# A change to a kernel

A Trainium2 kernel in raw Bass. Each change is traced through the code before it is run; then its result is given, and at the end why.

## The inputs

From the reference program:

~~~python
D_MODEL = 1024
BATCH = 1
SEQ = 256
DEPTH = 2
HEAD_DIM = 64
N_HEADS = 4
BRANCH_WIDTH = N_HEADS * HEAD_DIM
N_BRANCHES = 4
Q_BLOCK = 128
RMS_EPS = 1e-6
DSW_PATTERNS = ((128, 1), (512, 4), (2048, 16))
MLA_Q_RANK = 192
MLA_KV_RANK = 128
MLA_NOPE_DIM = 64
MLA_ROPE_DIM = 32
MLA_V_DIM = 64
ROPE_THETA = 10000.0
NSA_CMP_BLOCK = 32
NSA_CMP_STRIDE = 16
NSA_CMP_HIDDEN = 128
NSA_SEL_BLOCK = 64
NSA_TOP_N = 16
NSA_WINDOW = 512
NSA_KV_DIM = 64
NSA_FORCE_SCORE = 1e9
N_ALIBI_HEADS = 8
D_IN = sum(w for _, w in IN_SPLITS)
N_MIXERS = 2
N_ATTN_LAYERS = (DEPTH + 1) // 2
N_RWKV_LAYERS = DEPTH // 2
DA_HEADS = 8
DA_HEAD_DIM = D_MODEL // (2 * DA_HEADS)
DA_QBLOCK = 128
RMS_EPS_2 = 1e-5
RW_HEAD = 64
RW_HEADS = D_MODEL // RW_HEAD
RW_DECAY_LORA = max(32, int(round(1.8 * D_MODEL ** 0.5 / 32)) * 32)
RW_AAA_LORA = max(32, int(round(1.8 * D_MODEL ** 0.5 / 32)) * 32)
RW_MV_LORA = max(32, int(round(1.3 * D_MODEL ** 0.5 / 32)) * 32)
RW_GN_EPS = 64e-5
MOE_GROUPS = 4
def setup_inputs(seed=0):
    out = dict(first_inputs(seed))
    for name, value in second_inputs(seed + 1).items():
        if name != "x":
            out[name + "_2"] = value
    return out
def setup_inputs(seed=0):
    import zlib
    import numpy as np
    out = dict(_drawn_inputs(seed))
    spreads = {}
    factors = {'mla_q_norm': 7.563,
     'mla_kv_norm': 4.418,
     'nsa_b1': 8.0,
     'nsa_b2': 6.786,
     'b_merge': 8.0,
     'attn_subln_g_2': 6.259,
     'rw_w1_2': 8.0,
     'rw_w2_2': 8.0,
     'rw_a0_2': 5.66,
     'rw_k_k_2': 8.0,
     'rw_k_a_2': 7.034,
     'rw_lnx_g_2': 22.492,
     'rw_lnx_b_2': 24.318,
     'moe_rg_b_2': 8.0,
     'moe_re_b_2': 8.0}
    for name, (base, spread) in spreads.items():
        noise = np.random.default_rng([zlib.crc32(name.encode()), seed]).standard_normal(out[name].shape)
        drawn = base * np.exp(spread * noise) if base else spread * noise
        out[name] = __import__('jax').numpy.asarray(drawn.astype(out[name].dtype))
    for name, factor in factors.items():
        out[name] = (out[name] * factor).astype(out[name].dtype)
    return out
~~~

## The kernel

This version passes the check below. Parts that the changes do not touch are left out, as marked.

~~~python
import math
from contextlib import ExitStack
import numpy as np
import concourse.bass as bass
from concourse import mybir
F = mybir.dt.float32
ALU = mybir.AluOpType
ACT = mybir.ActivationFunctionType
AX = mybir.AxisListType.X
ADD, SUB, MUL, MAX, MIN = ALU.add, ALU.subtract, ALU.mult, ALU.max, ALU.min
P = 128
S = 256
D = 1024
NT = 2
KT = 8
# ... lines 16 to 24 left out
def tables():
    s = 2.0 ** -(np.arange(8) + 1.0)
    sl_a, sl_c = s[0::2], s[1::2]
    t = np.arange(S)
# ... lines 29 to 36 left out
        for tt in range(NT):
# ... lines 38 to 40 left out
    per_tile("bc", np.stack([np.where(dist >= 0, -sl_c[h] * dist, NEG) for h in HORD]))
    per_tile("cz", np.stack([causal] * 4))
    dc = t[:, None] - (np.arange(15) * 16 + 31)[None, :]
    cmp_b = np.full((NT, P, 4, 32), NEG)
    for u, h in enumerate(HORD):
        b = np.where(dc >= 0, -sl_c[h] * dc, NEG)
        cmp_b[:, :, u, :15] = b.reshape(NT, P, 15)
    for tt in range(NT):
        out[f"cm{tt}"] = cmp_b[tt].reshape(P, 128)
    strict = (t[:, None] < t[None, :]).astype(np.float64)
    out["st0"] = strict[:P, :]
    out["st1"] = strict[P:, P:]
    inv = 10000.0 ** (-np.arange(16) / 16.0)
    ang = (t[:, None] * inv[None, :]).reshape(NT, P, 16)
    for name, f in (("cos", np.cos), ("sin", np.sin)):
        v = f(ang).transpose(1, 0, 2)
        v = np.repeat(v[:, :, None, :], 4, axis=2).reshape(P, 8, 16)
        out[name] = np.concatenate([v, v], axis=1).reshape(P, 256)
    out["idn"] = np.eye(P)
# ... lines 60 to 66 stand in the diff
    out["mle"] = (a <= b).astype(float)
    out["m16"] = ((a < b) & (a // 16 == b // 16)).astype(float)
    out["n16"] = ((a > b) & (a // 16 == b // 16)).astype(float)
    out["m32"] = ((a < b) & (a // 16 != b // 16) & (a // 32 == b // 32)).astype(float)
    out["n32"] = ((a > b) & (a // 16 != b // 16) & (a // 32 == b // 32)).astype(float)
    out["m64"] = ((a < b) & (a // 32 != b // 32)).astype(float)
    out["n64"] = ((a > b) & (a // 32 != b // 32)).astype(float)
    out["mgt"] = (a > b).astype(float)
    out["i64"] = (a == b).astype(float)
    out["iog"] = np.tile(np.arange(4.0), (P, 1))
    out["ios"] = np.tile(np.arange(64.0), (P, 1))
    out["ioe"] = np.tile(np.arange(32.0), (P, 1))
    out["rst"] = np.tile((np.arange(S) % 64 != 0).astype(float), (P, 1))
    return {k: np.ascontiguousarray(v, np.float32) for k, v in out.items()}
FIRST_TABLES = ("ba0", "ba1", "bc0", "bc1", "cm0", "cm1", "st0", "cos", "sin", "upp")
class Queue:
    def __init__(self, name, sem, chained):
        self.name, self.sem, self.chained = name, sem, chained
        self.items, self.n, self.first = [], 0, []
    def add(self, fn, waits=(), inc=1, chain=None):
        waits = list(waits) + self.first
        self.first = []
        if (self.chained if chain is None else chain) and self.n:
            waits.append((self.sem, self.n))
        self.items.append((fn, waits, self.sem if inc else None, 1))
        self.n += 1 if inc else 0
        return (self.sem, self.n)
    def dma(self, out, in_, sem, waits=()):
        self.items.append((lambda e: e.dma_start(out, in_), list(waits) + self.first, sem, 16))
        self.first = []
    def last(self):
        return (self.sem, self.n)
    def ago(self, k):
        return (self.sem, self.n - k)
    def wait_for(self, eng, waits, seen):
        for w in waits:
            w = w() if callable(w) else w
            if w is None:
                continue
            s, v = w
            if v > seen.get(id(s), 0) and not (s is self.sem and not self.chained):
                eng.wait_ge(s, v)
                seen[id(s)] = v
    def split(self, flag, waits):
        self.outer, self.n0 = self.items, self.n
# ... lines 112 to 114 left out
    def other(self):
        self.yes, self.n1 = self.items, self.n
        self.items, self.n = [], self.n0
    def join(self):
        assert self.n == self.n1, (self.name, self.n - self.n0, self.n1 - self.n0)
        self.outer.append((self.fl[0], self.fl[1], (self.yes, self.items), None))
        self.items = self.outer
    def emit(self, eng, items=None, seen=None):
        seen = {} if seen is None else seen
        for fn, waits, sem, by in self.items if items is None else items:
            self.wait_for(eng, waits, seen)
            if by is None:
# ... lines 127 to 135 left out
            if sem is not None:
                ins.then_inc(sem, by)
class Chunk:
    def __init__(self, ap, tok):
        self.ap, self.tok, self.free = ap, tok, None
def program(nc, T, out, stop=None, dump=None):
    tabs = tables()
    with ExitStack() as ctx:
# ... lines 144 to 147 left out
        V = Queue("vector", sem("sv"), True)
        A = Queue("scalar", sem("sa"), True)
        G = Queue("gpsimd", sem("sg"), True)
        M = Queue("tensor", sem("sm"), False)
# ... lines 152 to 154 left out
        pfree = [[] for _ in range(4)]
        pnext = [0]
        def ps():
            i = pnext[0] % 4
            pnext[0] += 1
            return i, psum[i]
        def tt(q, o, a, b, op, *w, **k):
            return q.add(lambda e: e.tensor_tensor(o, a, b, op), w, **k)
        def ts(q, o, a, s1, s2, op0, op1, *w, **k):
            if op1 is None:
                return q.add(lambda e: e.tensor_scalar(o, a, s1, None, op0), w, **k)
            return q.add(lambda e: e.tensor_scalar(o, a, s1, s2, op0, op1), w, **k)
        def stt(o, a, s, b, op0, op1, *w, **k):
            return V.add(lambda e: e.scalar_tensor_tensor(out=o, in0=a, scalar=s, in1=b, op0=op0, op1=op1), w, **k)
        def red(o, a, op, *w, **k):
            return V.add(lambda e: e.tensor_reduce(o, a, AX, op), w, **k)
        def rec(o, a, *w, **k):
            return V.add(lambda e: e.reciprocal(o, a), w, **k)
        def cp(q, o, a, *w, **k):
            if q is A:
                return q.add(lambda e: e.activation(o, a, ACT.Copy), w, **k)
            return q.add(lambda e: e.tensor_copy(o, a), w, **k)
        def act(o, a, f, *w, bias=None, scale=1.0, acc=None, **k):
            kw = {"scale": scale}
            if bias is not None:
                kw["bias"] = bias
            if acc is not None:
                kw["accum_out"] = acc
            return A.add(lambda e: e.activation(o, a, f, **kw), w, **k)
        def ms(q, o, v, *w):
            return q.add(lambda e: e.memset(o, v), w)
        def mm(lst, *w):
            tok = None
            for n, (o, l, r, s0, s1) in enumerate(lst):
                end = n == len(lst) - 1
                tok = M.add(lambda e, o=o, l=l, r=r, s0=s0, s1=s1:
                            e.matmul(o, l, r, start=s0, stop=s1, skip_group_check=True),
                            w if n == 0 else (), inc=1 if end else 0)
            return tok
# ... lines 194 to 200 left out
        def barrier():
            toks = [q.last() for q in queues if q.n and q is not W]
            for q in (V, A, G, M):
                q.first += [t for t in toks if t[0] is not q.sem]
# ... lines 205 to 219 left out
        def load(*parts):
# ... lines 221 to 223 left out
            for j, (dst, src) in enumerate(parts):
                waits = []
                if j == 0 and old is not None:
                    waits = old if isinstance(old, list) else [lambda: old.free]
                W.dma(dst(ring[k]), src, rsem[k], waits)
# ... lines 229 to 235 left out
        def load_cols(ap, c0, w):
            c = load((cols(w, ap.shape[0] // P), wsrc(ap, c0, w)))
            c.v = c.ap[:, 0:ap.shape[0] // P * w].rearrange("p (k n) -> p k n", n=w)
            return c
        x = sb("x", 2 * D).rearrange("p (t d) -> p t d", t=NT)
        hb = sb("hb", 2 * D).rearrange("p (t d) -> p t d", t=NT)
        hT = sb("hT", 2 * D).rearrange("p (k s) -> p k s", k=KT)
        mT = sb("mT", 2 * D).rearrange("p (k s) -> p k s", k=KT)
# ... lines 244 to 246 left out
        def carve(w):
            a = arena[:, apos[0]:apos[0] + w]
            apos[0] += w
            assert apos[0] <= 21900, apos[0]
            return a
        s_c, s_f = sem("s_c"), sem("s_f")
        nload = {id(s_c): 0, id(s_f): 0}
        def start_load(dst, src, s=s_f):
            A.dma(dst, src, s)
            nload[id(s)] += 16
        tab = {}
# ... lines 258 to 266 left out
        vec = sb("vec", T["vecs"].shape[1])
        row = sb("row", T["rows"].shape[1])
        rw36 = sb("rw36", 2 * KT * 36).rearrange("p (l k n) -> p l k n", l=2, k=KT)
        lnr = [sb(f"lnr{i}", 2 * D).rearrange("p (a d) -> p a d", a=2) for i in range(1)]
# ... lines 271 to 282 left out
        A.first.append((rsem[1], 16))
# ... lines 284 to 308 left out
        VO, RO = vec_layout(), row_layout()
        def vcol(name, k=0, parts=slice(0, P)):
            o = VO[name] + k
            return vec[parts, o:o + 1]
# ... lines 313 to 346 left out
        def proj_T(lhs, rhs, nk, outs, *w):
            lst = []
            for o, c in outs:
                for k in range(nk):
                    lst.append((o, lhs[:, k, c], rhs[:, k, :], k == 0, k == nk - 1))
            return mm(lst, *w)
        def proj_tok(lhs, rhs, nk, o, c, *w):
            lst = []
            for t in range(NT):
                for k in range(nk):
                    lst.append((o[t], lhs[:, k, t * P:(t + 1) * P], rhs[:, k, c], k == 0, k == nk - 1))
            return mm(lst, *w)
# ... lines 359 to 361 left out
        def two(p, w):
            return p.rearrange("p (a n) -> p a n", a=2)[:, :, 0:w]
# ... lines 364 to 376 left out
        def exps4(t, mx, SL, guard):
            sm = sml(4)
            p4 = Pb[t][:, 0:4 * SL].rearrange("p (u n) -> p u n", u=4)
# ... lines 380 to 388 left out
        def attn4(score, scale, bias, vals, dst, fill, *w):
            got = {}
# ... lines 391 to 395 left out
            for t in (1, 0):
                p4, ri, tok = got[t]
# ... lines 398 to 425 left out
        def first_layer(l):
# ... lines 427 to 432 left out
            kT = carve(512).rearrange("p (j s) -> p j s", j=2)
# ... lines 434 to 460 left out
            def score_qk(q, k, t):
                SL = P * (t + 1)
# ... lines 463 to 467 left out
            def merge_gate(b, half, dst):
                c = load_cols(T["w_merge"][l, b], 512 * half, 512)
                def step(m):
# ... lines 471 to 475 left out
                    for n in range(2):
                        k = 2 * m + n
                        act(dst[:, k * 256:(k + 1) * 256], p[:, n * 256:(n + 1) * 256], ACT.Sigmoid, tok,
                            bias=vcol("bm", 32 * l + 8 * b + 4 * half + k))
# ... lines 480 to 482 left out
            def fill():
                b, half = gates_left.pop(0)
                step = merge_gate(b, half, sgates[b][:, 1024 * half:1024 * half + 1024])
# ... lines 486 to 510 left out
            barrier()
# ... lines 512 to 516 left out
            rT = carve(256).rearrange("p (k s) -> p k s", k=1)
# ... lines 518 to 554 left out
            e2 = cp(A, kT, p[:, 512:1024].rearrange("p (j s) -> p j s", j=2))
# ... lines 556 to 575 left out
            t1 = tmp[:, 0:256].rearrange("p (u n) -> p u n", u=16)
            x1, x2 = qk[:, :, 0:16], qk[:, :, 16:32]
# ... lines 578 to 594 left out
            def score_b(t):
                SL = P * (t + 1)
# ... lines 597 to 608 left out
            barrier()
# ... lines 610 to 621 left out
            blk = carve(480).rearrange("p (q n) -> p q n", q=32)
# ... lines 623 to 688 left out
            got = {}
# ... lines 690 to 697 left out
            for t in (1, 0):
                p4, ri, tok = got[t]
# ... lines 700 to 710 left out
            o4 = ob.rearrange("p t (h n) -> p (t h) n", h=4)
# ... lines 712 to 723 left out
            barrier()
# ... lines 725 to 763 left out
            i2, p2 = ps()
            tok = mm(lst, V.last(), *pfree[i])
            tok2 = mm([(p2[:, 0:512], tab["upp"], sp[1], True, True)], *pfree[i2])
# ... lines 767 to 787 left out
            for b in range(4):
                cb = load_cols(T["w_branch"][l, b], 0, D)
                for half in range(2):
                    i2, p2 = ps()
                    tok2 = proj_T(cb.v, yT[b], 2, [(p2[:, n * 256:(n + 1) * 256], slice((4 * half + n) * P, (4 * half + n + 1) * P))
                                                   for n in range(4)], cb.tok, A.last(), *pfree[i2])
                    cb.free = M.last()
                    if b < 3:
                        sg = sgates[b][:, 1024 * half:1024 * half + 1024]
                    else:
                        sg = sg3[half]
# ... lines 799 to 803 left out
                if b == 0:
                    sg3 = [tmp, Pb[1]]
                    for half in range(2):
                        step = merge_gate(3, half, sg3[half])
# ... lines 808 to 818 left out
            barrier()
# ... lines 820 to 849 left out
        def diff_attention():
            apos[0] = 0
            qT = carve(2048).rearrange("p (h s) -> p h s", h=8)
            kT = carve(2048).rearrange("p (h s) -> p h s", h=8)
# ... lines 854 to 881 left out
            for n in range(2):
                c = load_cols(wq, 2048 + 512 * n, 512)
                i, p = ps()
                o3 = p.rearrange("p (t n) -> p t n", t=NT)
# ... lines 886 to 890 left out
            def score(g, t):
                SL = P * (t + 1)
# ... lines 893 to 898 left out
            def front(g, t):
                SL = P * (t + 1)
                mx = scores4(t, score(g, t), SL, 0.125, tab[f"cz{t}"], False, *toks)
                return exps4(t, mx, SL, False)
            def back(g, t, p4, ri, tok):
                SL = P * (t + 1)
# ... lines 905 to 926 left out
            got = {}
# ... lines 928 to 942 left out
        def out_proj(w, srcT, lni, *wt):
# ... lines 944 to 953 left out
            barrier()
        def route(l, gates, sel):
# ... lines 956 to 992 left out
            e2 = carve(64).rearrange("p (t n) -> p t n", t=NT)
# ... lines 994 to 1007 left out
        def moe(l, lni):
# ... lines 1009 to 1021 left out
            sg = [carve(256).rearrange("p (k n) -> p k n", k=4) for _ in range(2)]
# ... lines 1023 to 1046 left out
            barrier()
            pg, pt = psum[2], psum[3]
            oh4, og4 = (a.rearrange("p (t e n) -> p t e n", t=NT, e=2) for a in (oh, og))
            def places(pr, *w):
                pr = min(pr, E // 2 - 1)
                e2 = slice(2 * pr, 2 * pr + 2)
                tt(V, oh4, bc(pos[:, :, e2].unsqueeze(3), [P, 2, 2, CAP]),
                   bc(tab["ios"].unsqueeze(1).unsqueeze(1), [P, 2, 2, CAP]), ALU.is_equal, *w)
                tt(V, og4, oh4, bc(gates[:, :, e2].unsqueeze(3), [P, 2, 2, CAP]), MUL)
            def gather(pr, buf, buf2, *w):
# ... lines 1057 to 1059 left out
                tok2 = tr([(buf2[:, t * P:(t + 1) * P], og[:, t * P:(t + 1) * P], idn) for t in range(NT)])
# ... lines 1061 to 1063 left out
                cp(A, ogT[pr % 2], buf2[:, 0:256], tok2)
                places(pr + 1, tok2)
            places(0)
            gather(0, psum[0], psum[1], V.last())
            for pr in range(E // 2):
                gu_c, dn_c = [], []
                for a in range(2):
                    wg = T["moe_w_gu_2"][l, 2 * pr + a]
                    gu_c.append([load_cols(wg, 0, 512), load_cols(wg, 512, 512)])
                for a in range(2):
                    dn_c.append(load_cols(T["moe_w_down_2"][l, 2 * pr + a], 0, D))
# ... lines 1075 to 1080 left out
                for a in range(2):
                    c0, c1 = gu_c[a]
                    lst = [(dst[:, n * 256:(n + 1) * 256], c.v[:, k, n * P:(n + 1) * P], hT[:, k, :], k == 0, k == KT - 1)
                           for dst, c in ((pg, c0), (pt, c1)) for n in range(4) for k in range(KT)]
                    tok = mm(lst, c0.tok, c1.tok, v_hid, a_all)
                    act(dsg, pg, ACT.Sigmoid, tok, V.last())
# ... lines 1087 to 1091 left out
                for a in range(2):
                    h3 = hid[a].rearrange("p (k s) -> p k s", k=4)
                    for t in range(NT):
# ... lines 1095 to 1097 left out
                        stt(acc[:, t, :], psum[t], gates[:, t, 2 * pr + a:2 * pr + a + 1], acc[:, t, :], MUL, ADD, tok)
                for _ in range(2):
                    mm([(pg[0:1, 0:1], idn[:, 0:1], idn[:, 0:1], True, True)], V.last())
                for _ in range(4):
                    act(pad[0:1], tab["one"][0:1, 0:1], ACT.Copy)
# ... lines 1103 to 1105 left out
                for a in range(2):
                    c0, c1 = gu_c[a]
                    o = pg[:, 512 * a:512 * a + 512]
                    lst = [(o[64 * m:64 * m + 64, :], xp[:, k, a * CAP:(a + 1) * CAP], c.v[:, k, :], k == 0, k == KT - 1)
                           for k in range(KT) for m, c in enumerate((c0, c1))]
# ... lines 1111 to 1115 left out
                for a in range(2):
                    o = psum[0][:, 512 * a:512 * a + 512]
                    tok = tr([(o[:, k * P:(k + 1) * P], gu[a][:, k * P:(k + 1) * P], idn) for k in range(4)], a_gu, v_all)
                    o4 = o.rearrange("p (k n) -> p k n", k=4)
                    act(sg[a], o4[:, :, 0:64], ACT.Sigmoid, tok)
                    tt(V, sg[a], sg[a], o4[:, :, 0:64], MUL, A.last())
                    tt(V, hs_[a], sg[a], o4[:, :, 64:128], MUL)
                v_hs = V.last()
                for n in range(2):
                    h = slice(n * 512, (n + 1) * 512)
# ... lines 1126 to 1128 left out
                for n in range(2):
                    h = slice(n * 512, (n + 1) * 512)
# ... lines 1131 to 1136 left out
                for a in range(2):
                    for c in gu_c[a]:
                        c.free = (M.sem, m0 + 1 + a)
                    dn_c[a].free = M.last()
            give_back()
            for k in range(4):
                pfree[k] = [V.last(), A.last()]
            dmp(f"moe{l}", acc)
            layer_norm(lambda t: acc[:, t, :], lni)
            barrier()
        def rwkv():
            apos[0] = 0
            def big():
                return carve(2048).rearrange("p (k s) -> p k s", k=KT)
            def flat(a):
                return a.rearrange("p k s -> p (k s)")
            rT, kT, kk, aT, Lc = (big() for _ in range(5))
            vt = carve(2048).rearrange("p (t n) -> p t n", t=NT)
            gt = carve(2048).rearrange("p (t n) -> p t n", t=NT)
            bon = carve(32).rearrange("p (t h) -> p t h", t=NT)
# ... lines 1157 to 1271 stand in the diff
            def half_of(a, c):
                return a.rearrange("p (u c n) -> p c u n", c=2, n=64)[64 * c:64 * c + 64, c]
            def rows_of(a, c):
                return u3(a)[64 * c:64 * c + 64]
# ... lines 1276 to 1295 stand in the diff
            ms(V, stb, 0.0)
            def mask(k, parts=slice(0, P)):
                return bc(tab[k][parts].unsqueeze(1), [parts.stop - parts.start, 16, 64])
            def spread(q, dst, src, t, *w):
                d5 = dst.rearrange("p (k c a n) -> p a k c n", k=KT, c=2, a=2)
                for hh in range(2):
                    h = slice(64 * hh, 64 * hh + 64)
                    tok = cp(q, d5[h, hh], src[h, :, t * P:(t + 1) * P].rearrange("p k (c n) -> p k c n", c=2), *w)
                return tok
            def pair(dst, lhs, rhs, t, m, *w):
                i, p = ps()
                r4 = rhs.rearrange("p (k c n) -> p k c n", k=KT, c=2)
                tok = mm([(p[64 * c:64 * c + 64, k * P:(k + 1) * P], lhs[:, k, t * P + 64 * c:t * P + 64 * c + 64],
                           r4[:, k, c, :], True, True) for k in range(KT) for c in range(2)], *w, *pfree[i])
                pfree[i] = [tt(V, u3(dst), u3(p), mask(m), MUL, tok)]
                return tok
            free = [zero] * 4
            place = (dict(a=0, b=2, r=1), dict(a=3, b=0, r=2))
            for t in range(NT):
                d, pl = B[t], place[t]
                ta = spread(A, bd[pl["a"]], aa, t, free[pl["a"]])
                tb = spread(A, bd[pl["b"]], bT, t, free[pl["b"]])
                t_r = spread(V, bd[pl["r"]], rT, t, free[pl["r"]])
                pair(d["N"], bT, bd[pl["a"]], t, "mlt", ta)
                free[pl["a"]] = pair(d["ak"], kT, bd[pl["a"]], t, "mlt")
                free[pl["b"]] = pair(d["D"], aa, bd[pl["b"]], t, "mgt", tb)
                pair(d["rb"], bT, bd[pl["r"]], t, "mle", t_r)
                free[pl["r"]] = pair(d["rk"], kT, bd[pl["r"]], t, "mle")
            for t in range(NT):
                d = B[t]
                d["nb"], d["db"] = (bd[1], bd[3]) if t == 0 else (bd[0], bd[2])
                fr = (free[1], free[3]) if t == 0 else (free[0], free[2])
                for src, dst, one, m, big_, f in ((d["N"], d["n"], d["Y"], "m16", d["nb"], fr[0]),
                                                  (d["D"], d["d"], d["X"], "n16", d["db"], fr[1])):
                    tok = tt(V, u3(dst), u3(src), mask(m), MUL)
                    for c in range(2):
                        tok2 = cp(A, half_of(big_, c), rows_of(dst, c), tok, f)
# ... lines 1333 to 1386 stand in the diff
                    for c in range(2):
                        h = slice(64 * c, 64 * c + 64)
# ... lines 1389 to 1416 stand in the diff
                for src, dst in ((bT, d["btok"]), (kT, d["ktok"])):
                    i, p = ps()
                    tok = tr([(p[:, k * P:(k + 1) * P], src[:, k, t * P:(t + 1) * P], idn) for k in range(KT)],
                             V.last(), A.last(), *pfree[i])
                    pfree[i] = [cp(A, dst, p, tok)]
            def blk_(a, c, u):
                return a[64 * c:64 * c + 64, u * 64:(u + 1) * 64]
            for t in range(NT):
                d = B[t]
                i, p = ps()
                tok = mm([(blk_(p, c, u), blk_(d["ak"], c, u), blk_(vt[:, t, :], c, u), True, True)
                          for u in range(16) for c in range(2)], V.last(), *pfree[i])
                pfree[i] = [cp(V, d["mv"], p, tok)]
            barrier()
            s3 = stb.rearrange("p (k a n) -> p k a n", k=KT, a=2)
            for t in range(NT):
                d, v_, y = B[t], vt[:, t, :], hb[:, t, :]
                mv, U = d["mv"], d["U"]
                for c in range(2):
                    rows = slice(64 * c, 64 * c + 64)
                    tk = slice(t * P + 64 * c, t * P + 64 * c + 64)
# ... lines 1438 to 1440 left out
                    i2, p2 = ps()
                    tok2 = mm([(p2[rows, k * P:(k + 1) * P], rT[:, k, tk], stb[:, k * P:(k + 1) * P], True, True)
                               for k in range(KT)], *pfree[i2])
                    pfree[i] = [tt(V, mv[rows], mv[rows], p[rows], ADD, tok)]
                    v_mv = V.last()
                    pfree[i2] = [cp(A, y[rows], p2[rows], tok2)]
                    i, p = ps()
                    tok = mm([(blk_(p, c, u), blk_(d["Y"], c, u), blk_(mv, c, u), True, True) for u in range(16)],
                             v_mv, *pfree[i])
                    pfree[i] = [cp(V, U[rows], p[rows], tok)]
                    i2, p2 = ps()
                    lst2 = []
                    for u in range(16):
                        k, hh = u // 2, u % 2
                        o = p2[64 * hh:64 * hh + 64, k * 64:(k + 1) * 64]
                        lst2.append((o, blk_(d["btok"], c, u), blk_(U, c, u), True, False))
                        lst2.append((o, blk_(d["ktok"], c, u), blk_(v_, c, u), False, True))
                    tok2 = mm(lst2, V.last(), *pfree[i2])
                    s2 = st.rearrange("p k n -> p (k n)")
                    tt(V, s2, s2, p2[:, 0:512], ADD, tok2)
                    pfree[i2] = [V.last()]
                    e = tt(V, st, st, bc(pc[:, :, 2 * t + c:2 * t + c + 1], [P, 8, 64]), MUL)
                    cp(A, s3[64:128, :, 1], st[64:128], e)
                    cp(V, s3[0:64, :, 0], st[0:64])
                    i, p = ps()
                    lst = []
                    for u in range(16):
                        lst.append((blk_(p, c, u), blk_(d["rb"], c, u), blk_(U, c, u), True, False))
                        lst.append((blk_(p, c, u), blk_(d["rk"], c, u), blk_(v_, c, u), False, True))
                    tok = mm(lst, *pfree[i])
                    pfree[i] = [tt(V, y[rows], y[rows], p[rows], ADD, tok, A.last())]
            for k in spare_k:
                rwait[k] = [V.last(), A.last(), M.last()]
                order.append(k)
            lnfree[0] = V.last()
            dmp("wkv", hb)
            r, rtok = rows_in(4)
            h16 = hb.rearrange("p t (h n) -> p (t h) n", h=16)
            sq = flat(rT).rearrange("p (u n) -> p u n", u=32)
            mu, va = carve(32), carve(32)
            red(mu, h16, ADD, M.last())
            ts(V, mu, mu, 1.0 / 64, None, MUL, None)
            tt(V, h16, h16, bc(mu.unsqueeze(2), [P, 32, 64]), SUB)
# ... lines 1484 to 1487 left out
            tt(V, hb, hb, bc(r[:, 0:1, :], [P, 2, D]), MUL, rtok)
            lnfree[0] = tt(V, hb, hb, bc(r[:, 1:2, :], [P, 2, D]), ADD)
            tt(V, sq, vt.rearrange("p t (h n) -> p (t h) n", h=16),
               bc(bon.rearrange("p t h -> p (t h)").unsqueeze(2), [P, 32, 64]), MUL)
            tt(V, h16, h16, sq, ADD)
            tt(V, hb, hb, gt, MUL)
            oT = kT
            e = to_T(hb, oT, V.last())
            out_proj(T["rw_w_o_2"][0], oT, 3, *e)
        s_o = sem("s_o")
        if stop is None or stop[0] != "l":
            final_norm()
            dmp("x1", x)
            if stop != "fn":
                diff_attention()
                dmp("xa", x)
                if stop != "da":
# ... lines 1505 to 1507 left out
                    if stop != "m0":
                        rwkv()
                        dmp("xr", x)
# ... lines 1511 to 1513 left out
        A.items.append((lambda e: None, [(s_o, 16)], None, 0))
        for d in dumps:
            A.items.append((lambda e: None, [d], None, 0))
        block = ctx.enter_context(nc.Block())
        @block.sync
        def _(eng):
            W.emit(eng)
        @block.gpsimd
        def _(eng):
            G.emit(eng)
        @block.scalar
        def _(eng):
            A.emit(eng)
        @block.tensor
        def _(eng):
            M.emit(eng)
        @block.vector
        def _(eng):
# ... lines 1532 to 1584 left out
def kernel(**inputs):
# ... lines 1586 to 1589 left out
    T = {k: nc.dram_tensor(f"in_{k}", a.shape, mybir.dt.from_np(a.dtype), kind="ExternalInput").ap() for k, a in arrays.items()}
# ... lines 1591 to 1594 left out
~~~

## The check

Each version is built for the chip and then run in the instruction-level simulator with its race detector on. The run must end, and the outputs must be finite and agree with the reference within bounds. A version can fail by a data race, a semaphore race, a deadlock, NaN or inf, wrong values, a read of memory that it has not written, or a refusal by the build. The simulator fills memory that was never written with NaN and refuses most reads of bytes that still belong to an earlier tile.

## Change 1, to the kernel above

~~~diff
--- before.py
+++ after.py
@@ -60,7 +60,8 @@
     i = np.arange(P)
     out["upp"] = (i[:, None] > i[None, :]).astype(float)
     out["one"] = np.ones((P, P))
-    out["blk"] = (i[:, None] // 64 == i[None, :] // 64).astype(float)
+    out["hnd32"] = (i[:, None] // 64 == np.arange(32)[None, :]).astype(float)
+    out["dnh"] = (i[:, None] % 32 == i[None, :] // 64).astype(float)
     out["hnd"] = (i[:, None] // 64 == np.arange(2)[None, :]).astype(float)
     a, b = i[:, None] % 64, np.arange(64)[None, :]
     out["mlt"] = (a < b).astype(float)
@@ -1157,115 +1158,125 @@
             pc = carve(32).rearrange("p (k c) -> p k c", k=KT)
             st = carve(512).rearrange("p (k n) -> p k n", k=KT)
             mark = apos[0]
-            xx, xm, lw = (big() for _ in range(3))
-            lo1 = carve(512)
+            xx, xa_, lw = (big() for _ in range(3))
+            xb_, xc_ = mT, hb.rearrange("p t d -> p (t d)").rearrange("p (k s) -> p k s", k=KT)
+            loT, om = carve(256), carve(8)
             xe = to_T(x, hT, V.last())
             ts(V, xx[:, :, 0:1], hT[:, :, 0:1], -1.0, None, MUL, None, *xe)
             tt(V, xx[:, :, 1:S], hT[:, :, 0:S - 1], hT[:, :, 1:S], SUB)
-            def mix(i):
+            def mix(i, dst, *w):
                 for k in range(KT):
-                    stt(xm[:, k, :], xx[:, k, :], vcol("mu", 8 * i + k), hT[:, k, :], MUL, ADD, M.last())
-                return V.last()
-            for n, d in ((0, rT), (1, kT)):
-                xw = mix(n)
+                    tok = stt(dst[:, k, :], xx[:, k, :], vcol("mu", 8 * i + k), hT[:, k, :], MUL, ADD, *w)
+                return tok
+            def proj(n, xw, src, d):
                 for half in range(2):
                     c = load_cols(T["rw_w_rkv_2"][0, n], 512 * half, 512)
                     i, p = ps()
-                    tok = proj_T(c.v, xm, KT, [(p[:, m * 256:(m + 1) * 256], slice(m * P, (m + 1) * P)) for m in range(4)],
+                    tok = proj_T(c.v, src, KT, [(p[:, m * 256:(m + 1) * 256], slice(m * P, (m + 1) * P)) for m in range(4)],
                                  c.tok, xw, *pfree[i])
-                    c.free = M.last()
+                    c.free = tok
                     pfree[i] = [cp(A, d[:, 4 * half:4 * half + 4, :], p.rearrange("p (k s) -> p k s", k=4), tok)]
-            xw = mix(2)
-            for half in range(2):
-                c = load_cols(T["rw_w_rkv_2"][0, 2], 512 * half, 512)
-                i, p = ps()
-                o3 = p.rearrange("p (t n) -> p t n", t=NT)
-                tok = proj_tok(xm, c.v, KT, [o3[:, t, :] for t in range(NT)], slice(0, 512), c.tok, xw, *pfree[i])
-                c.free = M.last()
-                pfree[i] = [cp(A, vt[:, :, 512 * half:512 * half + 512], o3, tok)]
+                return tok
+            xk, xw, xa = mix(1, xa_), mix(3, xb_), mix(4, xc_)
+            tk_ = proj(1, xk, xa_, kT)
             c = load((cols(288), T["lora1"].rearrange("(k p) n -> p k n", p=P)))
             lv = c.ap[:, 0:KT * 288].rearrange("p (k n) -> p k n", k=KT)
             c2 = load((lambda s: s[:, 0:1024], T["lora2"]), (lambda s: s[:, 1024:2048], T["rw_g2_2"][0, 0:128]),
                       (lambda s: s[0:32, 2048:3072], T["rw_g2_2"][0, 128:160]))
             lora2, g2a, g2b = c2.ap[:, 0:1024], c2.ap[:, 1024:2048], c2.ap[0:32, 2048:3072]
+            i, p = ps()
+            tw = mm([(p[0:64, 0:256], lv[:, k, 0:64], xb_[:, k, :], k == 0, k == 7) for k in range(KT)], c.tok, xw, *pfree[i])
+            ta = mm([(p[64:128, 512:768], lv[:, k, 64:128], xc_[:, k, :], k == 0, k == 7) for k in range(KT)], xa)
+            act(loT[0:64], p[0:64, 0:256], ACT.Tanh, tw)
+            e = cp(A, loT[64:128], p[64:128, 512:768], ta)
+            pfree[i] = [e]
+            for k in range(KT):
+                tkk = act(kk[:, k, :], kT[:, k, :], ACT.Copy, scale=vcol("kk", k))
+            xr = mix(0, xa_, tk_)
+            for base, dst, bias in ((0, lw, "w0"), (64, aT, "a0")):
+                for half in range(2):
+                    i, p = ps()
+                    tok = mm([(p[:, n * 256:(n + 1) * 256], lora2[base:base + 64, (4 * half + n) * P:(4 * half + n + 1) * P],
+                               loT[base:base + 64, :], True, True) for n in range(4)], e, c2.tok, *pfree[i])
+                    for n in range(4):
+                        t_ = act(dst[:, 4 * half + n, :], p[:, n * 256:(n + 1) * 256], ACT.Sigmoid, tok,
+                                 bias=vcol(bias, 4 * half + n))
+                    pfree[i] = [t_]
+            tq = tt(V, flat(Lc), flat(kk), flat(kk), MUL, tkk)
+            xg = mix(5, xb_, tw)
+            xv = mix(2, xc_, ta)
+            tr_ = proj(0, xr, xa_, rT)
+            tr_e = A.last()
+            i, p = ps()
+            tok = mm([(p[32 * (k % 4):32 * (k % 4) + 32, 512 * (k // 4):512 * (k // 4) + 256], tab["hnd32"], Lc[:, k, :], True, True)
+                      for k in range(KT)], tq, *pfree[i])
+            ln = xx[:, 0:2, :]
+            ts(V, ln, two(p, 256), 1e-24, None, MAX, None, tok)
+            pfree[i] = [V.last()]
+            act(ln, ln, ACT.Sqrt, V.last())
+            tl = rec(ln, ln, A.last())
+            tsum = tok
+            i, p = ps()
+            lst = [(p[:, 0:256], lv[:, k, 128:256], xb_[:, k, :], k == 0, k == 7) for k in range(KT)]
+            lst += [(p[0:32, 256:512], lv[:, k, 256:288], xb_[:, k, :], k == 0, k == 7) for k in range(KT)]
+            tg = tok = mm(lst, xg, *pfree[i])
+            c.free = M.last()
+            sg = xx[:, 2:4, :]
+            act(sg[:, 0, :], p[:, 0:256], ACT.Sigmoid, tok, xv)
+            e = act(sg[0:32, 1, :], p[0:32, 256:512], ACT.Sigmoid)
+            pfree[i] = [e]
+            kk4 = kk.rearrange("p (h n) s -> p n h s", h=2)
+            for n0 in range(0, 4, 2):
+                i, p = ps()
+                tok = mm([(p[:, n * 512 + half * 256:n * 512 + half * 256 + 256], tab["dnh"][32 * (n0 + n):32 * (n0 + n) + 32, :],
+                           ln[32 * (n0 + n):32 * (n0 + n) + 32, half, :], True, True) for half in range(2) for n in range(2)],
+                         tl, *pfree[i])
+                pfree[i] = [tt(V, kk4[:, n0:n0 + 2], kk4[:, n0:n0 + 2], p.rearrange("p (n h s) -> p n h s", n=2, h=2), MUL, tok)]
+            tkk = V.last()
+            for t in range(NT):
+                i, p = ps()
+                tok = mm([(p[:, n * 512:(n + 1) * 512], a[:, t * P:(t + 1) * P], b[:, n * 512:(n + 1) * 512], a is not sgb, a is sgb)
+                          for n in range(2) for sgb in (sg[0:32, 1, :],) for a, b in ((sg[:, 0, :], g2a), (sgb, g2b))],
+                         e, *pfree[i])
+                pfree[i] = [cp(A, gt[:, t, :], p, tok)]
+            c2.free = M.last()
+            tg2 = M.last()
+            for half in range(2):
+                c = load_cols(T["rw_w_rkv_2"][0, 2], 512 * half, 512)
+                i, p = ps()
+                o3 = p.rearrange("p (t n) -> p t n", t=NT)
+                tok = proj_tok(xc_, c.v, KT, [o3[:, t, :] for t in range(NT)], slice(0, 512), c.tok, xv, *pfree[i])
+                c.free = M.last()
+                pfree[i] = [cp(A, vt[:, :, 512 * half:512 * half + 512], o3, tok)]
             spare_k = [order.pop(0) for _ in range(3)]
             spare = [ring[k] for k in spare_k]
             for k in spare_k[0:2]:
                 zero = ms(G, ring[k], 0.0, lambda old=rwait[k]: old.free)
-            loT = lo1[:, 0:256]
-            xw = mix(3)
-            i, p = ps()
-            tok = mm([(p[0:64, 0:256], lv[:, k, 0:64], xm[:, k, :], k == 0, k == 7) for k in range(KT)], c.tok, xw, *pfree[i])
-            e = act(loT[0:64], p[0:64, 0:256], ACT.Tanh, tok)
-            pfree[i] = [e]
-            xw = mix(4)
-            i, p = ps()
-            tok = mm([(p[64:128, 0:256], lv[:, k, 64:128], xm[:, k, :], k == 0, k == 7) for k in range(KT)], xw, *pfree[i])
-            e = cp(A, loT[64:128], p[64:128, 0:256], tok)
-            pfree[i] = [e]
-            xw = mix(5)
-            i, p = ps()
-            lst = [(p[:, 0:256], lv[:, k, 128:256], xm[:, k, :], k == 0, k == 7) for k in range(KT)]
-            lst += [(p[0:32, 256:512], lv[:, k, 256:288], xm[:, k, :], k == 0, k == 7) for k in range(KT)]
-            tok = mm(lst, xw, *pfree[i])
-            c.free = M.last()
-            sg = xx[:, 0:2, :]
-            act(sg[:, 0, :], p[:, 0:256], ACT.Sigmoid, tok, V.last())
-            e = act(sg[0:32, 1, :], p[0:32, 256:512], ACT.Sigmoid)
-            pfree[i] = [e]
-            for t in range(NT):
-                i, p = ps()
-                tok = mm([(p[:, n * 512:(n + 1) * 512], a[:, t * P:(t + 1) * P], b[:, n * 512:(n + 1) * 512], a is not sgb, a is sgb)
-                          for n in range(2) for sgb in (sg[0:32, 1, :],) for a, b in ((sg[:, 0, :], g2a), (sgb, g2b))],
-                         e, c2.tok, *pfree[i])
-                pfree[i] = [cp(V, gt[:, t, :], p, tok)]
-            for base, dst, bias in ((0, lw, "w0"), (64, aT, "a0")):
-                for half in range(2):
-                    i, p = ps()
-                    tok = mm([(p[:, n * 256:(n + 1) * 256], lora2[base:base + 64, (4 * half + n) * P:(4 * half + n + 1) * P],
-                               loT[base:base + 64, :], True, True) for n in range(4)], A.last(), *pfree[i])
-                    for n in range(4):
-                        e = act(dst[:, 4 * half + n, :], p[:, n * 256:(n + 1) * 256], ACT.Sigmoid, tok,
-                                bias=vcol(bias, 4 * half + n))
-                    pfree[i] = [e]
-            c2.free = M.last()
-            ts(V, flat(lw), flat(lw), -math.exp(-0.5), None, MUL, None, A.last())
+            ts(V, om, vec[:, VO["ka"]:VO["ka"] + 8], -1.0, 1.0, MUL, ADD)
             for k in range(KT):
-                ts(V, kk[:, k, :], kT[:, k, :], vcol("kk", k), None, MUL, None)
-            tt(V, flat(xm), flat(kk), flat(kk), MUL, M.last())
-            for half in range(2):
-                i, p = ps()
-                tok = mm([(p[:, n * 512:(n + 1) * 512], tab["blk"], xm[:, 4 * half + 2 * n:4 * half + 2 * n + 2, :], True, True)
-                          for n in range(2)], V.last(), *pfree[i])
-                x4 = flat(xx)[:, 1024 * half:1024 * half + 1024]
-                ts(V, x4, p, 1e-24, None, MAX, None, tok)
-                pfree[i] = [V.last()]
-            act(flat(xx), flat(xx), ACT.Sqrt, V.last())
-            rec(flat(xx), flat(xx), A.last())
-            tt(V, flat(kk), flat(kk), flat(xx), MUL)
+                ts(V, xb_[:, k, :], aT[:, k, :], vcol("ka", k), om[:, k:k + 1], MUL, ADD, t_, tg)
+            tt(V, flat(kT), flat(xb_), flat(kT), MUL)
             for k in range(KT):
-                ts(V, xm[:, k, :], aT[:, k, :], vcol("ka", k), vcol("ka", k), MUL, SUB)
-            stt(flat(kT), flat(xm), 1.0, flat(kT), ADD, MUL)
+                stt(xa_[:, k, :], rT[:, k, :], vcol("rk", k), kT[:, k, :], MUL, MUL, tr_e)
+            i, p = ps()
+            tok = mm([(p[:, t * 512 + 2 * k:t * 512 + 2 * k + 2], xa_[:, k, t * P:(t + 1) * P], tab["hnd"], True, True)
+                      for t in range(NT) for k in range(KT)], V.last(), *pfree[i])
             for k in range(KT):
-                stt(xm[:, k, :], rT[:, k, :], vcol("rk", k), kT[:, k, :], MUL, MUL)
-            i, p = ps()
-            tok = mm([(p[:, t * 512 + 2 * k:t * 512 + 2 * k + 2], xm[:, k, t * P:(t + 1) * P], tab["hnd"], True, True)
-                      for t in range(NT) for k in range(KT)], V.last(), *pfree[i])
+                V.add(lambda e, k=k: e.tensor_tensor_scan(Lc[:, k, :], tab["rst"], lw[:, k, :], 0.0, MUL, ADD), [tsum])
+            dec = -math.exp(-0.5)
+            t1 = tt(V, flat(lw), flat(Lc), flat(lw), SUB)
             pfree[i] = [cp(V, bon, two(p, 16), tok)]
-            for k in range(KT):
-                V.add(lambda e, k=k: e.tensor_tensor_scan(Lc[:, k, :], tab["rst"], lw[:, k, :], 0.0, MUL, ADD))
-            act(flat(xx), flat(Lc), ACT.Exp, V.last())
-            tt(V, flat(rT), flat(rT), flat(xx), MUL, A.last())
+            e1 = act(flat(xx), flat(Lc), ACT.Exp, t1, tg2, scale=dec)
+            e3 = act(flat(xb_), flat(Lc), ACT.Exp, scale=-dec)
+            e2 = act(flat(lw), flat(lw), ACT.Exp, scale=dec)
+            tt(V, flat(aT), flat(aT), flat(kk), MUL)
+            tt(V, flat(rT), flat(rT), flat(xx), MUL, e1)
             cp(V, pc, xx.rearrange("p k (c s) -> p k c s", c=4)[:, :, :, 63])
-            tt(V, flat(lw), flat(Lc), flat(lw), SUB)
-            act(flat(xm), flat(lw), ACT.Exp, V.last(), M.last())
-            act(flat(xx), flat(Lc), ACT.Exp, V.last(), scale=-1.0)
-            tt(V, flat(kT), flat(kT), flat(xx), MUL, A.last())
-            tt(V, flat(aT), flat(aT), flat(kk), MUL)
-            tt(V, flat(aT), flat(aT), flat(xx), MUL)
-            stt(flat(kk), flat(kk), -1.0, flat(xm), MUL, MUL)
+            tt(V, flat(kT), flat(kT), flat(xb_), MUL, e3)
+            tt(V, flat(aT), flat(aT), flat(xb_), MUL)
+            stt(flat(kk), flat(kk), -1.0, flat(lw), MUL, MUL, e2)
+            barrier()
             bT, aa = aT, kk
-            barrier()
             apos[0] = mark
             def u3(a):
                 return a.rearrange("p (u n) -> p u n", n=64)
@@ -1276,20 +1287,17 @@
             hbf = hb.rearrange("p t d -> p (t d)")
             own = carve(5120)
             lf, hf, mf = flat(Lc), flat(hT), flat(mT)
-            pieces = [own[:, 1024 * m:1024 * m + 1024] for m in range(5)]
-            pieces += [f[:, 1024 * m:1024 * m + 1024] for f in (lf, hf, mf) for m in range(2)]
-            pieces.insert(2, lnr[0][:, 0, :])
+            ones = [own[:, 1024 * m:1024 * m + 1024] for m in range(5)]
+            ones.append(lnr[0][:, 0, :])
             stb = carve(1024)
             B = []
             for t in range(NT):
-                d = {"nd": (hbf if t else spare[2][:, 0:2048])}
-                d["N"], d["D"] = d["nd"][:, 0:1024], d["nd"][:, 1024:2048]
-                if t == 0:
-                    d["n"], d["Y"] = spare[2][:, 2048:3072], spare[2][:, 3072:4096]
-                else:
-                    d["n"], d["Y"] = pieces.pop(), pieces.pop()
-                for k in ("d", "X", "ak", "rb", "rk"):
-                    d[k] = pieces.pop()
+                d = {"nd": (hbf if t else spare[2][:, 0:2048]), "P": (hf if t else spare[2][:, 2048:4096]), "Q": (mf if t else lf)}
+                for two_, names in (("nd", "ND"), ("P", "nY"), ("Q", "dX")):
+                    for m in range(2):
+                        d[names[m]] = d[two_][:, 1024 * m:1024 * m + 1024]
+                for k in ("rb", "rk", "ak"):
+                    d[k] = ones.pop(0)
                 B.append(d)
             bd = [spare[m // 2][:, 2048 * (m % 2):2048 * (m % 2) + 2048] for m in range(4)]
             ms(V, st.rearrange("p k n -> p (k n)"), 0.0)
@@ -1333,54 +1341,33 @@
                     tt(V, u3(one), u3(dst), mask("i64"), ADD)
                 d["bd"] = tok2
                 d["st"] = V.last()
-            def prod(lhs, rhs, *w):
-                i, p = ps()
-                tok = mm([(p[:, u * 64:(u + 1) * 64], lhs[:, u * P:(u + 1) * P], rhs[:, u * 64:(u + 1) * 64], True, True)
-                          for u in range(16)], *w, *pfree[i])
-                return i, p, tok
-            for t in range(NT):
-                d = B[t]
-                i, p, tok = prod(d["db"], d["n"], d["bd"], d["st"])
-                i2, p2, tok2 = prod(d["nb"], d["d"])
-                tn = cp(V, d["n"], p, tok)
-                pfree[i] = [tn]
-                tokd = cp(V, d["d"], p2, tok2)
-                pfree[i2] = [tokd]
-                for src, dst, f in ((d["n"], d["nb"], tn), (d["d"], d["db"], tokd)):
-                    for c in range(2):
-                        d["bd"] = cp(A, half_of(dst, c), rows_of(src, c), f, tok2)
-                d["st"] = tokd
-            for step in range(2):
+            def prod(lhs, rhs, g, *w):
+                i, p = ps()
+                r4 = rhs.rearrange("p (m u n) -> p u m n", m=2, n=64)
+                o4 = p.rearrange("p (u m n) -> p u m n", m=2, n=64)
+                tok = mm([(o4[:, u - 8 * g], lhs[:, u * P:(u + 1) * P], r4[:, u], True, True)
+                          for u in range(8 * g, 8 * g + 8)], *w, *pfree[i])
+                return i, p.rearrange("p (u m n) -> p m u n", m=2, n=64), tok
+            for step in range(4):
                 for t in range(NT):
                     d = B[t]
                     w = [d["bd"], d["st"]]
                     for g in range(2):
-                        got = []
-                        for lhs, x1, x2 in ((d["db"], d["n"], d["Y"]), (d["nb"], d["d"], d["X"])):
-                            i, p = ps()
-                            lst = []
-                            for u in range(8 * g, 8 * g + 8):
-                                for m, x_ in enumerate((x1, x2)):
-                                    o = (u - 8 * g) * P + 64 * m
-                                    lst.append((p[:, o:o + 64], lhs[:, u * P:(u + 1) * P], x_[:, u * 64:(u + 1) * 64], True, True))
-                            got.append((i, p, mm(lst, *w, *pfree[i]), x1, x2))
-                            w = []
+                        us = slice(8 * g, 8 * g + 8)
+                        got = [prod(d["db"], d["P"], g, *w), prod(d["nb"], d["Q"], g)]
                         both = got[1][2]
-                        for (i, p, tok, x1, x2), big_ in zip(got, (d["nb"], d["db"])):
-                            p4 = p.rearrange("p (u m n) -> p u m n", m=2, n=64)
-                            us = slice(8 * g, 8 * g + 8)
-                            tn = cp(V, u3(x1)[:, us], p4[:, :, 0], tok)
-                            d["st"] = tt(V, u3(x2)[:, us], u3(x2)[:, us], p4[:, :, 1], ADD)
-                            pfree[i] = [d["st"]]
-                            for c in range(2):
-                                d["bd"] = cp(A, half_of(big_, c)[:, us], rows_of(x1, c)[:, us], tn, both)
-            for t in range(NT):
-                d = B[t]
-                i, p, tok = prod(d["db"], d["Y"], d["bd"], d["st"])
-                i2, p2, tok2 = prod(d["nb"], d["X"])
-                pfree[i] = [tt(V, d["Y"], d["Y"], p, ADD, tok)]
-                pfree[i2] = [tt(V, d["X"], d["X"], p2, ADD, tok2)]
-                d["st"], d["bd"] = V.last(), tok2
+                        for (i, p, tok), pw, inv, big_ in zip(got, "nd", "YX", ("nb", "db")):
+                            if step < 3:
+                                tn = cp(V, u3(d[pw])[:, us], p[:, 0], tok)
+                            if step:
+                                tn_ = tt(V, u3(d[inv])[:, us], u3(d[inv])[:, us], p[:, 1], ADD, tok)
+                            d["st"] = V.last()
+                            pfree[i] = [V.last()]
+                            if step < 3:
+                                for c in range(2):
+                                    d["bd"] = cp(A, half_of(d[big_], c)[:, us], rows_of(d[pw], c)[:, us], tn, both)
+                            else:
+                                d["bd"] = both
             for mn, md in (("m32", "n32"), (None, "n64")):
                 for t in range(NT):
                     d = B[t]
@@ -1389,28 +1376,33 @@
                         tt(V, half_of(d["db"], c), rows_of(d["D"], c), mask(md, h), MUL, d["bd"])
                         if mn:
                             tt(V, half_of(d["nb"], c), rows_of(d["N"], c), mask(mn, h), MUL)
-                    i, p, tok = prod(d["db"], d["Y"], V.last(), d["st"])
-                    pfree[i] = [cp(A, d["n"], p, tok)]
-                    d["c"] = A.last()
-                    if mn:
-                        i, p, tok2 = prod(d["nb"], d["X"])
-                        pfree[i] = [cp(V, d["d"], p, tok2)]
-                        d["c2"] = V.last()
-                    for c in range(2):
-                        d["b"] = cp(A, half_of(d["db"], c), rows_of(d["X"], c), tok)
-                        if mn:
-                            d["b"] = cp(A, half_of(d["nb"], c), rows_of(d["Y"], c), tok2)
+                    d["m"] = V.last()
                 for t in range(NT):
                     d = B[t]
-                    i, p, tok = prod(d["db"], d["n"], d["b"], d["c"])
-                    d["bd"] = tok
-                    if mn:
-                        i2, p2, tok2 = prod(d["nb"], d["d"], d["c2"])
-                        d["bd"] = tok2
-                    pfree[i] = [tt(V, d["Y"], d["Y"], p, ADD, tok, d["bd"])]
-                    if mn:
-                        pfree[i2] = [tt(V, d["X"], d["X"], p2, ADD)]
-                    d["st"] = V.last()
+                    w = [d["m"], d["st"]]
+                    for g in range(2):
+                        us = slice(8 * g, 8 * g + 8)
+                        i, p, tok = prod(d["db"], d["P"], g, *w)
+                        pfree[i] = [cp(V, u3(d["n"])[:, us], p[:, 1], tok)]
+                        for c in range(2):
+                            d["b"] = cp(A, half_of(d["db"], c)[:, us], rows_of(d["X"], c)[:, us], tok)
+                        if mn:
+                            i, p, tok = prod(d["nb"], d["Q"], g)
+                            pfree[i] = [cp(V, u3(d["d"])[:, us], p[:, 1], tok)]
+                            for c in range(2):
+                                d["b"] = cp(A, half_of(d["nb"], c)[:, us], rows_of(d["Y"], c)[:, us], tok)
+                        d["c"] = V.last()
+                for t in range(NT):
+                    d = B[t]
+                    got = []
+                    for g in range(2):
+                        us = slice(8 * g, 8 * g + 8)
+                        got = [("Y",) + prod(d["db"], d["P"], g, d["b"], d["c"])]
+                        if mn:
+                            got.append(("X",) + prod(d["nb"], d["Q"], g))
+                        for inv, i, p, tok in got:
+                            pfree[i] = [tt(V, u3(d[inv])[:, us], u3(d[inv])[:, us], p[:, 0], ADD, tok)]
+                    d["st"], d["bd"] = V.last(), M.last()
             for t in range(NT):
                 d = B[t]
                 d["mv"], d["U"], d["btok"], d["ktok"] = d["n"], d["X"], d["d"], bd[t][:, 0:1024]
~~~

### Trace

1. The hunks in order.
- Tables: `blk` [128,128] goes; `hnd32` [128,32] and `dnh` [128,128] come.
- Projections: `xm` becomes `xa_` (arena), `xb_` (`mT`) and `xc_` (`hb`); `lo1` of 512 columns becomes `loT` 256 plus `om` 8. Order is now k, lora w/a, r, norm, gate, v; scaling by `dec` moves into the Exp activations.
- Buffers: the list `pieces` becomes pairs `P`=(n,Y), `Q`=(d,X) and six `ones`.
- Inversion: `prod` takes a pair and a group `g`; four uniform steps replace square, two steps, and last.
- Merge: the m32/n64 stages use the same `prod`.

2. Tables. Does `hnd32` leave PSUM rows unwritten that `two(p, 256)` reads? For k=0 the output is rows 0:32, columns 0:256; k=3 rows 96:128; k=4 rows 0:32, columns 512:768; k=7 rows 96:128 of the second bank. All 128 rows of both halves are written. Columns 2 to 31 of `hnd32` are zero, so those rows become 1e-24, then 1e-12, then 1e12: finite. `dnh` has `i % 32 == col // 64`, so only rows 0 and 1 of each 32 contribute, and 1e12 meets exact zeros. Four `start` matmuls share a bank but lie in four quadrants; the Trainium skill's PSUM page makes the cleared region bank × quadrants written, and none accumulates.

3. `dnh` matmuls start at partitions 0, 32, 64, 96. The TensorE page lists 0/32/64/96 as tile positions for operands and output, so 96 is allowed there. Different row tiles of one tiling mode may not write one PSUM bank × quadrant at once. With n0=0 the order is (half0,n0) at column 0, (half0,n1) at 512, (half1,n0) at 256, (half1,n1) at 768: row tile 0 stays in the first bank and row tile 32 in the second. With n0=2 another PSUM slot is taken. Closed by `n * 512 + half * 256`.
 Mapping: `kk4` has k = 4h+n, and the sums lie at partition 32(k%4), half k//4. They agree.

4. `mT` and `hb` as scratch. Does anything still use them? `moe` ends in `layer_norm` and `barrier()`, which makes V wait for A and M. Inside: `mix(3, xb_)` is read by `tw`, and `mix(5, xb_, tw)` overwrites after it; `mix(4, xc_)` is read by `ta`, and `mix(2, xc_, ta)` waits. `mix(0, xa_, tk_)` waits for the second k half. Each closes on its token.

5. Lora PSUM. `tw` writes rows 0:64 of bank 0, `ta` rows 64:128 at 512, bank 1, so tanh may read bank 0 while `ta` runs. `e` is chained after tanh, and `pfree[i] = [e]` covers both. The lora2 matmuls wait `e, c2.tok`.
 `kk` by `act(..., ACT.Copy, scale=vcol(...))`: the ScalarE page permits a per-partition pointer scale, and `kT` was written by A itself, chained. `tq` waits `tkk`.

6. `xx` reuse. `ln = xx[:, 0:2]` is written by V after `mix(2)` on the chained V. `sg = xx[:, 2:4]` is written by A after `xv`. `e1` overwrites all of `xx`: it waits `t1` and `tg2`, and `tg2` follows both the `dnh` matmuls (reading `ln`) and the gate matmuls (reading `sg`) on M. Closed.

7. `Lc` holds squares, then the scan. M reads it in the `hnd32` matmul; the scans wait `[tsum]`. `lw` and `aT` come from A; V waits `t_`, the last sigmoid. `xb_` is rewritten by V under `tg`, the gate matmul that read it. `xa_` is rewritten under `tr_e`, an A copy that waited for the second r half. `e3` writes `xb_` after `t1`, which follows V's read in `tt(kT, xb_, kT)`. `pc` is written after `e1`; `kk` uses `lw` under `e2`.
 Arithmetic: k(a·ka + 1 − ka) equals the old k(1 + a·ka − ka). Cumulated sigmoid times `dec` equals cumulating the scaled one; `lw` = Lc − lw is the exclusive sum. Same values.

8. PSUM rotation and deadlock. Slots by order: k0,k1=0,1 (relative), lora1=2, lora2=3,0,1,2, r=3,0, hnd32=1, g=2, dnh=3,0, gate=1,2, v=3,0, bon=1. Each reuse waits `pfree` set by an instruction that precedes it in every queue's needs. The chain hnd32 → V clamp → A sqrt → V reciprocal → dnh runs forward; A's sigmoids for `sg` sit after the sqrt, whose input does not need them. No cycle.
 Ring: eight loads both before and after, in another order. Lora frees (`c.free`, `c2.free`) are set before v's matmuls on M, so v loads reusing those slots wait on earlier M work. The ring size is in left-out lines; `zero` waits `old.free`, which every chunk now has set, and spare[2] is covered by `barrier()`.

9. Arena: 264 columns instead of 512, less. Six `ones` serve three names for two t: own0..2, then own3, own4, `lnr`. As before, `lnr` holds t=1's `ak`. `spare[2]` holds ND and nY of t=0; `lf` holds Q of t=0, `hf` and `mf` P and Q of t=1. None overlap, and their old contents end at `barrier()`. The table growth is 32 columns, 128 bytes.

10. `prod`. For u=0, g=0: rhs is n[0:64] and Y[0:64] (step 1024), output columns 0:128. For u=15, g=1: output block 7, columns 896:1024. Each matmul stays in one bank. Both halves of P and Q are written before: `n` by the mask, `Y` by adding `i64`; same for d, X.
 Step 0: n becomes n², Y unchanged (`if step`). Step 1: Y += n²Y, n⁴. Step 2: Y += n⁴Y, n⁸. Step 3: Y += n⁸Y, no square. This equals the removed sequence.

11. Hazards in the step. g=0 writes units 0..7 of n, Y, nb, db while g=1 reads units 8..15: disjoint. nb is read by `got[1]` and db by `got[0]`; A waits `both`, the later M token, and the PSUM page says matmuls complete in program order. V's write of n[us] waits the matmul that read P[us]. The next step waits `d["bd"]` (last A) and `d["st"]` (last V). At step 3 `d["bd"] = both`, and V's mask writes into db and nb wait for it; A's step-2 writes precede that M token.

12. Merge. `p[:, 1]` is mask·Y, put into n[us]; then db[us] takes X under `tok`. A reads X after M, which waited `st`. Does V's write of n[us] disturb g=1? That reads units 8..15 only. The third loop waits `d["b"], d["c"]`; `p[:, 0]` is db·n, added to Y[us] after the matmul that also reads Y[us] as the unused half. `got` is emptied per g and drained inside the g loop. For `None`, nb and X are untouched, and only Y is used later; X becomes U. `d["bd"] = M.last()` guards the next masks.

13. After: `btok` = d, `ktok` = bd[t] are A writes waiting on a later M token, so earlier reads of bd are done. Names: `prod` no longer shares its old form anywhere printed, `P` the constant is not rebound, and `c` still names the lora1 chunk at `c.free` because `proj` has its own. Whether left-out lines still read `tab["blk"]` cannot be seen.

14. Forecast: no fault found. The riskiest new access is A's Exp over `xx`, closed by `t1, tg2`; next come the row-tile matmuls at partition 96, closed by the bank split. What remains is operand legality at 96 and in the pointer-scaled Copy, both supported by the skill. A pass is expected.

Verdict before the run: it passes the check (chance of passing: 80 in 100).

### Result

The version passed the check.

## Why change 1 passed

A near version failed with a data race:

~~~text
PsumBankConflict: PSUM bank conflict (core 0): PE WRITE(ps3) and the earlier PE WRITE(ps3) both use PSUM bank 6, partitions 0-31, and nothing orders them: the earlier instruction is PE instruction #3706 and engine PE is only synchronized with PE instructions through #3689. PSUM collision: two Tensor Engine matmuls from different row tiles (stationary operands at SBUF partitions 0 and 32, tiling mode 32x128) write the same PSUM bank quadrant (partitions 0-127 and 0-127) without ordering. The PE array runs different row tiles of one tiling mode concurrently; on trn2 this is NRT error 1004 (PSUM_COLLISION) at 4 or more fp32 columns per matmul and silently wrong sums at 1-2 columns.
[cut]
~~~

From that version to this one:

~~~diff
--- before.py
+++ after.py
@@ -1226,10 +1226,11 @@
             e = act(sg[0:32, 1, :], p[0:32, 256:512], ACT.Sigmoid)
             pfree[i] = [e]
-            for half in range(2):
-                i, p = ps()
-                tok = mm([(p[:, n * 256:(n + 1) * 256], tab["dnh"][32 * n:32 * n + 32, :], ln[32 * n:32 * n + 32, half, :], True, True)
-                          for n in range(4)], tl, *pfree[i])
-                k4 = flat(kk)[:, 1024 * half:1024 * half + 1024]
-                pfree[i] = [tt(V, k4, k4, p, MUL, tok)]
+            kk4 = kk.rearrange("p (h n) s -> p n h s", h=2)
+            for n0 in range(0, 4, 2):
+                i, p = ps()
+                tok = mm([(p[:, n * 512 + half * 256:n * 512 + half * 256 + 256], tab["dnh"][32 * (n0 + n):32 * (n0 + n) + 32, :],
+                           ln[32 * (n0 + n):32 * (n0 + n) + 32, half, :], True, True) for half in range(2) for n in range(2)],
+                         tl, *pfree[i])
+                pfree[i] = [tt(V, kk4[:, n0:n0 + 2], kk4[:, n0:n0 + 2], p.rearrange("p (n h s) -> p n h s", n=2, h=2), MUL, tok)]
             tkk = V.last()
             for t in range(NT):
~~~

The place most likely to break was the norm broadcast: `dnh` and `ln` are sliced at partitions 0, 32, 64 and 96, so consecutive matmuls are different row tiles. The deciding rule, from the message and the Trainium skill's PSUM page, is that different row tiles must not write one PSUM bank quadrant at the same time.

The output slice `n * 512 + half * 256` keeps this right. On the first trip row tile 0 writes columns 0:256 and 256:512, all in one bank, and row tile 32 writes 512:768 and 768:1024, in the other. `range(0, 4, 2)` puts row tiles 64 and 96 in another `ps()` slot, split the same way. Each slot waits on its `pfree`, and the reordered view `kk4` matches the new column order.

The near version wrote `p[:, n * 256:(n + 1) * 256]` for n from 0 to 3. There n=0 and n=1 shared one bank, and n=2 and n=3 the other. Its message names `ps3`, bank 6 and stationary partitions 0 and 32: n=0 and n=1, likely at columns 0:256 and 256:512. Nothing waits between the matmuls of one `mm` list, hence "nothing orders them". The n=2 and n=3 pair has the same shape; no conflict between those two is in the printed part of the message.

The trace in hindsight. The forecast was right. Step 3 decided it: it listed the columns 0, 512, 256, 768 and gave each row tile its own bank, the property the near version lacked. Recounted: the `ps()` order in step 8, where the first `dnh` slot is 3, in line with `ps3`; the eight ring loads; the table growth of 128 − 128 + 32 = 32 columns; `lnr` as `ak` of t=1 in both versions; and four `prod` steps, the last adding to `Y` the eighth power of the masked matrix times `Y`.

Step 8 rested on left-out lines for the ring size, and step 13 left open a hidden read of `tab["blk"]`. The pass settles both for the build and the simulator, along with the legality of start partition 96; a run on a chip is not run.

To carry over. When a change cuts a matmul's contraction into 32-partition row tiles, list the PSUM bank of every output in issue order and check that different row tiles of one unordered list never share a bank quadrant.
